# A change to a kernel

A Trainium2 kernel in raw Bass. Each change is traced through the code before it is run; then its result is given, and at the end why.

## The inputs

From the reference program:

~~~python
D_MODEL = 1024
BATCH = 1
SEQ = 1024
DEPTH = 1
CHUNK = 64
Q_BLOCK = 128
D_MIX = D_MODEL
GLA_WIDTH = D_MIX // 2
GLA_HEADS = 4
GLA_DV = GLA_WIDTH // GLA_HEADS
GLA_DK = GLA_DV // 2
GLA_LOWRANK = 16
GLA_TAU = 16.0
DIFF_WIDTH = D_MIX - GLA_WIDTH
DIFF_HEADS = 4
DIFF_DV = DIFF_WIDTH // DIFF_HEADS
DIFF_DQK = DIFF_DV // 2
ROPE_DIM = DIFF_DQK // 4
ROPE_THETA = 500000.0
MEM_LEN = 256
CROSS_HEADS = 4
CROSS_DH = D_MODEL // CROSS_HEADS
EPS = 1e-6
GLA_QK = GLA_HEADS * GLA_DK
DIFF_QK = DIFF_HEADS * 2 * DIFF_DQK
IN_SPLITS = (GLA_QK, GLA_QK, GLA_WIDTH, GLA_WIDTH, GLA_LOWRANK,
             DIFF_QK, DIFF_QK, DIFF_WIDTH, DIFF_WIDTH)
D_IN = 2 * GLA_QK + 2 * GLA_WIDTH + GLA_LOWRANK + 2 * DIFF_QK + 2 * DIFF_WIDTH
kernel_name = "hybrid_gla_diffattn_parallel_heads"
_drawn_inputs = setup_inputs
def setup_inputs(seed: int = 0) -> dict:
    key = jax.random.key(seed)
    ks = jax.random.split(key, 24)
    f32 = jnp.float32
    nrm = lambda k, shape, scale: jax.random.normal(k, shape, f32) * scale
    x = jax.random.normal(ks[0], (BATCH, SEQ, D_MODEL), f32)
    mem = jax.random.normal(ks[1], (BATCH, MEM_LEN, D_MODEL), f32)
    start = jax.random.randint(ks[2], (BATCH, 1), 0, 1024, dtype=jnp.int32)
    positions = (start + jnp.arange(SEQ, dtype=jnp.int32)[None, :]).astype(jnp.int32)
    return {
        "x": x,
        "mem": mem,
        "positions": positions,
        "norm_mix_w": 1.0 + nrm(ks[3], (DEPTH, D_MODEL), 0.02),
        "w_in": nrm(ks[4], (DEPTH, D_MODEL, D_IN), D_MODEL ** -0.5),
        "w_alpha2": nrm(ks[5], (DEPTH, GLA_LOWRANK, GLA_QK), GLA_LOWRANK ** -0.5),
        "b_alpha2": nrm(ks[6], (DEPTH, GLA_QK), 0.1),
        "gla_norm_w": 1.0 + nrm(ks[7], (DEPTH, GLA_DV), 0.02),
        "lam_q1": nrm(ks[8], (DEPTH, DIFF_DQK), 0.1),
        "lam_k1": nrm(ks[9], (DEPTH, DIFF_DQK), 0.1),
        "lam_q2": nrm(ks[10], (DEPTH, DIFF_DQK), 0.1),
        "lam_k2": nrm(ks[11], (DEPTH, DIFF_DQK), 0.1),
        "diff_norm_w": 1.0 + nrm(ks[12], (DEPTH, DIFF_DV), 0.02),
        "w_out": nrm(ks[13], (DEPTH, D_MIX, D_MODEL), D_MIX ** -0.5),
        "norm_cross_w": 1.0 + nrm(ks[14], (DEPTH, D_MODEL), 0.02),
        "norm_mem_w": 1.0 + nrm(ks[15], (DEPTH, D_MODEL), 0.02),
        "w_cq": nrm(ks[16], (DEPTH, D_MODEL, D_MODEL), D_MODEL ** -0.5),
        "w_ckv": nrm(ks[17], (DEPTH, D_MODEL, 2 * D_MODEL), D_MODEL ** -0.5),
        "w_co": nrm(ks[18], (DEPTH, D_MODEL, D_MODEL), D_MODEL ** -0.5),
        "final_norm_w": 1.0 + nrm(ks[19], (D_MODEL,), 0.02),
    }
def setup_inputs(seed=0):
    import zlib
    import numpy as np
    out = dict(_drawn_inputs(seed))
    spreads = {}
    factors = {'norm_mix_w': 3.011,
     'b_alpha2': 3.294,
     'gla_norm_w': 7.163,
     'lam_k1': 8.0,
     'lam_q2': 8.0,
     'diff_norm_w': 8.0,
     'norm_cross_w': 8.0,
     'norm_mem_w': 8.0,
     'final_norm_w': 2.838}
    for name, (base, spread) in spreads.items():
        noise = np.random.default_rng([zlib.crc32(name.encode()), seed]).standard_normal(out[name].shape)
        drawn = base * np.exp(spread * noise) if base else spread * noise
        out[name] = __import__('jax').numpy.asarray(drawn.astype(out[name].dtype))
    for name, factor in factors.items():
        out[name] = (out[name] * factor).astype(out[name].dtype)
    return out
~~~

## The kernel

This version passes the check below. Parts that the changes do not touch are left out, as marked.

~~~python
import math
from contextlib import ExitStack
import numpy as np
from concourse import mybir
F32 = mybir.dt.float32
F32R = mybir.dt.float32r
BF16 = mybir.dt.bfloat16
I32 = mybir.dt.int32
U32 = mybir.dt.uint32
ALU = mybir.AluOpType
ACT = mybir.ActivationFunctionType
AX = mybir.AxisListType
P = 128
S, D, M = 1024, 1024, 256
TT, KT, MT = S // P, D // P, M // P
EPS = 1e-6
CH = 64
GH, GDK, GDV, RANK = 4, 64, 128, 16
DH_N, DQK, DV = 4, 64, 128
XH, XD = 4, 256
ROPE, THETA = 16, 500000.0
LAM_INIT = 0.8 - 0.6 * math.exp(0.0)
NPAIR = GH // 2
NCH = S // CH
GLA_STEPS, DIFF_STEPS = NPAIR * TT, DH_N * TT
NEG = -1e30
C_GQ, C_GK, C_GV, C_GG, C_GA, C_DQ = 0, 256, 512, 1024, 1536, 1552
WC = 512
# ... lines 29 to 35 stand in the diff
    GROUPS += [("cq", 0), ("cq", 1), ("co", 0), ("co", 1)]
def group_stages():
    use = [[("G0", n, c) for n in range(2) for c in range(4)]]
    use += [[("proj", p * TT + t) for t in range(TT)] for p in range(NPAIR)]
    use += [[("proj", GLA_STEPS + h * TT + t) for t in range(TT)] for h in range(DH_N)]
    use += [[("K", 4 * g + c) for c in range(4)] for g in range(2)]
    use += [[("V", g, m) for m in range(MT)] for g in range(2)]
    use += [[("X", g, t) for t in range(TT)] for g in range(2)]
    for half in range(2):
        use += [[("Q", half, 2 * g + c // 2, c % 2) for c in range(4)] for g in range(2)]
# ... lines 46 to 52 stand in the diff
                plan.append(("sq", tiles[n]))
            if 1 <= n <= len(tiles):
# ... lines 55 to 69 stand in the diff
            plan.extend([("qk", s + 1), ("kdT", s + 1)])
# ... lines 71 to 130 stand in the diff
            plan.append(("C", half, 1, t))
            plan.append(("fin", 4 * half + t))
# ... lines 133 to 151 stand in the diff
NTH = {}
for _stage in PLAN:
    SEEN[_stage[0]] = SEEN.get(_stage[0], 0) + 1
    NTH[_stage] = SEEN[_stage[0]]
def at(kind, *which):
    return NTH[(kind, *which)]
def rings(kinds):
    out = {}
    for stage in PLAN:
        if stage[0] in kinds:
            out[stage] = len(out)
    return out
TR = rings({"TQK", "T", "MT", "HT", "PT"})
PJ = rings({"K", "V", "X", "Q", "O", "C"})
# ... lines 166 to 175 left out
def wait(eng, sem, value):
    if value > 0:
        eng.wait_ge(sem, value)
def build(nc, a, out):
    with ExitStack() as ctx:
        def sb(name, shape, dt=F32, stack=ctx):
            return stack.enter_context(nc.sbuf_tensor(name, shape, dt))
        def sem(name):
            return ctx.enter_context(nc.semaphore(name))
        bank0 = ctx.enter_context(nc.psum_tensor("bank0", [P, 512], F32))
        bank1 = ctx.enter_context(nc.psum_tensor("bank1", [P, 512], F32))
        wide = ctx.enter_context(nc.psum_tensor("banks2to5", [P, 4, 512], F32))
        bank6 = ctx.enter_context(nc.psum_tensor("bank6", [P, 512], F32))
        bank7 = ctx.enter_context(nc.psum_tensor("bank7", [P, 512], F32))
        banks = [bank0[:, :], bank1[:, :]] + [wide[:, j, :] for j in range(4)] + [bank6[:, :], bank7[:, :]]
        actT_hi = sb("actT_hi", [P, KT, S], F32R)
        actT_lo = sb("actT_lo", [P, KT, S], F32R)
# ... lines 193 to 195 left out
        ident = sb("ident", [P, P])
# ... lines 197 to 199 left out
        nw_mix = sb("nw_mix", [P, KT])
# ... lines 201 to 214 left out
        rs_x = sb("rs_x", [P, 2 * TT])
# ... lines 216 to 222 left out
        neg_max = sb("neg_max", [P, 2, 2])
        neg_maxs = sb("neg_maxs", [P, 2, 2])
        exp_sum = sb("exp_sum", [P, 2, 2])
        inv_sum = sb("inv_sum", [P, 1])
# ... lines 227 to 232 stand in the diff
        memT_hi = sb("memT_hi", [P, KT, M], F32R, part1)
        memT_lo = sb("memT_lo", [P, KT, M], F32R, part1)
        gate = sb("gate", [P, 512], F32, part1)
# ... lines 236 to 245 left out
        zone_a = ExitStack()
        stage_in = sb("stage_in", [P, NSTAGE, D], F32, zone_a)
        g_u = sb("g_u", [P, NPAIR, 512], F32, zone_a)
# ... lines 249 to 259 stand in the diff
        pos_i = sb("pos_i", [P, TT], I32, zone_a)
        pos_f = sb("pos_f", [P, TT], F32, zone_a)
        ang = sb("ang", [P, TT, ROPE // 2], F32, zone_a)
        ang_k = sb("ang_k", [P, TT, ROPE // 2], I32, zone_a)
# ... lines 264 to 290 left out
        x_res = sb("x_res", [P, TT, D])
# ... lines 292 to 296 left out
        cq_lo = sb("cq_lo", [P, 2, 512], F32R)
        cpT_hi = sb("cpT_hi", [P, MT, 512], F32R)
        cpT_lo = sb("cpT_lo", [P, MT, 512], F32R)
# ... lines 300 to 305 stand in the diff
        d_mixg = [sem(f"gla_mix_stored{j}") for j in range(2)]
        d_mixd = [sem(f"diff_mix_stored{j}") for j in range(4)]
        d_tile = [sem(f"mixed_tile_loaded{j}") for j in range(2)]
        d_xres = [sem(f"residual_loaded{j}") for j in range(TT)]
        d_fw = sem("final_weights_loaded")
        d_out = sem("out_stored")
        pool_c = sem("pool_consts")
        dve_c = sem("dve_consts")
        act_c = sem("act_consts")
        dve_step = sem("dve_step")
        act_step = sem("act_step")
# ... lines 317 to 323 stand in the diff
        g0_pe, g0_dve = sem("gqk_pe"), sem("gqk_done")
        prep_dve = sem("gla_zeros")
        qk_act, qk_dve = sem("gla_qk_hi"), sem("gla_qk_lo")
        kd_pe, kd_act, kd_dve = sem("kendT_pe"), sem("kendT_hi"), sem("kendT_lo")
        pj_pe, pj_act, pj_dve = sem("proj_pe"), sem("proj_act"), sem("proj_dve")
        sc_pe, sc_cp, sc_act, sc_dve = sem("gla_scores_pe"), sem("gla_masked"), sem("gla_scores_hi"), sem("gla_scores_lo")
        kv_pe, st_dve, st_act, stl_dve = sem("gla_kv_pe"), sem("state_ready"), sem("state_hi"), sem("state_lo")
        o_pe, o_act, o_dve, o_pool, of_dve = (sem(n) for n in (
            "gla_out_pe", "gla_out_squares", "gla_out_var", "gla_out_rsqrt", "gla_out_done"))
        ring_pe, ring_act, ring_dve = sem("turned_pe"), sem("turned_hi"), sem("turned_lo")
        s_pe, s_max, s_act, s_dve = sem("scores_pe"), sem("scores_max"), sem("scores_exp"), sem("maps_combined")
# ... lines 335 to 341 stand in the diff
        w_of = {n: a[n][0].rearrange("(k p) n -> k p n", p=P) for n in ("w_out", "w_cq", "w_ckv", "w_co")}
        def weight_tile(n):
            kind, *which = GROUPS[n // KT]
            k = n % KT
# ... lines 346 to 350 left out
            if kind == "diff":
                four = w_in[k, :, C_DQ:C_DQ + 2048].rearrange("p (j c) -> p j c", j=4)
# ... lines 353 to 363 left out
        def cols(t, n=1):
            return slice(t * P, (t + n) * P)
# ... lines 366 to 368 left out
        def ring_job(stage):
# ... lines 370 to 381 left out
            t, kk = w
# ... lines 383 to 385 left out
        def late_job(stage):
# ... lines 387 to 393 left out
            if kind == "Q":
                return cq_hi[:, w[2], :], cq_lo[:, w[2], :], ps, XD ** -0.5
            d = 2 * w[1] + w[2]
            return actT_hi[:, d, 512:1024], actT_lo[:, d, 512:1024], ps, None
# ... lines 398 to 404 stand in the diff
            def load_weight(n):
                if n < len(GROUPS) * KT:
                    src, _ = weight_tile(n)
                    dst = w_raw[:, n % NRAW, :]
                    if len(src.shape) == 3:
# ... lines 410 to 416 stand in the diff
                (nw_head[:, 0:1], a["gla_norm_w"][0].rearrange("(p o) -> p o", o=1)),
# ... lines 418 to 432 stand in the diff
                if kind == "tr" and w[1] == 1 and w[0] + NSTAGE < TT + MT:
                    sp.wait_ge(tr_pe, at("tr", w[0], 1))
                    load_input(w[0] + NSTAGE)
                elif kind == "w":
                    if w[0] + NRAW < len(GROUPS) * KT:
                        sp.wait_ge(w_dve, w[0] + 1)
                        load_weight(w[0] + NRAW)
                elif kind == "ofin":
                    s = w[0]
                    p, t = divmod(s, TT)
                    sp.wait_ge(of_dve, at("ofin", s))
                    sp.dma_start(mixed[cols(t), 256 * p:256 * p + 256],
                                 mix_out[:, 256 * (s % 2):256 * (s % 2) + 256]).then_inc(d_mixg[s % 2], 16)
                elif kind == "pvfin":
                    i = w[0]
                    h, t = divmod(i, TT)
                    sp.wait_ge(pf_dve, at("pvfin", i))
# ... lines 450 to 506 left out
        def _(act):
            steps = [0]
            def then_wait(ins):
                steps[0] += 1
                ins.then_inc(act_step, 1)
                act.wait_ge(act_step, steps[0])
# ... lines 513 to 519 left out
            def copy(dst, src, scale=1.0):
                return act.activation(dst, src, ACT.Copy, scale=scale)
            for stage in PLAN:
                kind, *w = stage
                if kind == "const":
                    act.wait_ge(dve_c, 2)
                    act.activation(sin2[:, :, :, :], ang2[:, :, :, :], ACT.Sin).then_inc(act_c, 1)
                    act.activation(lam_s[:, 2:4], lam_s[:, 0:2], ACT.Exp).then_inc(act_c, 1)
# ... lines 528 to 531 left out
                elif kind == "scale":
                    t = w[0]
                    act.wait_ge(rs_ok, at("sq", t))
                    copy(stage_in[:, t % NSTAGE, :], stage_in[:, t % NSTAGE, :],
                         rs_in[:, t:t + 1]).then_inc(scaled, 1)
                elif kind == "tr":
                    hi, _ = input_dest(*w)
                    act.wait_ge(tr_pe, at(*stage))
                    ps = banks[w[1]].rearrange("p (j c) -> p j c", j=4)
                    copy(hi, ps).then_inc(tr_act, 1)
                elif kind == "w":
                    n = w[0]
# ... lines 544 to 549 stand in the diff
                    _, scale = weight_tile(n)
                    copy(w_hi[:, n % NW, :], w_raw[:, n % NRAW, :],
                         1.0 if scale is None else scale).then_inc(w_act, 1)
                elif kind == "gate":
# ... lines 554 to 561 left out
                    then_wait(act.activation(g_l[:, :, :], g_u[:, :, :], ACT.Abs))
                    then_wait(act.activation(g_l[:, :, :], g_l[:, :, :], ACT.Exp, scale=-1.0))
                    act.activation(g_l[:, :, :], g_l[:, :, :], ACT.Ln, bias=1.0).then_inc(ls_act, 1)
                    c = slice(512 * n, 512 * n + 512)
                    act.wait_ge(gG_dve, n + 1)
                    act.activation(q_dec[:, :, c], g_l[:, :, :], ACT.Exp, scale=1.0 / 16).then_inc(ge_act, 1)
# ... lines 568 to 596 left out
                elif kind == "sc":
# ... lines 598 to 601 left out
                    copy(sc_hi[:, :, :], sc_f[:, :, :]).then_inc(sc_act, 1)
                elif kind == "kv":
                    s = w[0]
                    for n in new_states(s):
# ... lines 606 to 608 left out
                        copy(st_hi[:, n % 4, :], state[:, n % 2, :]).then_inc(st_act, 1)
# ... lines 610 to 614 left out
                elif kind == "proj":
                    s = w[0]
                    i = s - GLA_STEPS
                    act.wait_ge(pj_pe, s + 1)
                    if i >= 2:
# ... lines 620 to 629 stand in the diff
                elif kind in ("TQK", "T", "MT", "HT", "PT"):
                    act.wait_ge(ring_pe, TR[stage] + 1)
                    if stage == ("TQK", 0):
                        act.wait_ge(qk_dve, GLA_STEPS)
                        act.wait_ge(kd_pe, GLA_STEPS)
                    elif kind == "TQK":
                        act.wait_ge(s_pe, w[0])
                    elif stage == ("T", 0, 0):
                        act.wait_ge(of_dve, GLA_STEPS)
                    elif kind == "T":
                        act.wait_ge(pv_pe, w[0])
                    elif kind == "MT":
                        act.wait_ge(pj_pe, GLA_STEPS + DIFF_STEPS)
                    elif kind == "HT":
                        act.wait_ge(pr_pe, PJ[("X", 1, w[0])] + 1 if w[0] < 4 else PJ[("Q", 0, 3, 1)] + 1)
                    elif w[1] or w[0]:
                        prev = ("O", w[0], w[1] - 1, 1) if w[1] else ("O", 0, XH - 1, 1)
                        act.wait_ge(pr_pe, PJ[prev] + 1)
                    hi, _, ps = ring_job(stage)
                    copy(hi, ps).then_inc(ring_act, 1)
                elif kind == "S":
# ... lines 651 to 655 left out
                    for m in range(2):
                        last = act.activation(
                            prob[:, m, 0:n], wide[:, 2 * m:2 * m + 2, :].rearrange("p j c -> p (j c)")[:, 0:n],
                            ACT.Exp, scale=DQK ** -0.5, bias=neg_maxs[:, i % 2, m:m + 1],
                            accum_out=exp_sum[:, i % 2, m:m + 1])
                    last.then_inc(s_act, 1)
                elif kind == "PV":
                    i = w[0]
                    act.wait_ge(pv_pe, i + 1)
                    square(bank1[:, 0:P], sq_o[:, i % 2, 0:1], pv_act, i + 1)
                elif kind in ("Ke", "V", "Q", "O"):
                    job = ("K", w[0]) if kind == "Ke" else stage
                    act.wait_ge(pr_pe, PJ[job] + 1)
                    if stage == ("Ke", 0):
                        act.wait_ge(pf_dve, DIFF_STEPS)
                    if stage == ("O", 0, 0, 0):
                        act.wait_ge(pr_pe, PJ[("X", 1, TT - 1)] + 1)
                    if stage == ("O", 1, 0, 0):
                        act.wait_ge(pr_pe, PJ[("C", 0, 1, 3)] + 1)
# ... lines 675 to 677 left out
                    hi, _, ps, scale = late_job(job)
                    copy(hi, ps, 1.0 if scale is None else scale).then_inc(pr_act, 1)
                elif kind == "nsq":
                    t = w[0]
# ... lines 682 to 708 stand in the diff
                    act.wait_ge(pr_dve, PJ[("C", t // 4, 1, t % 4)] + 1)
                    square(x_res[:, t, :], sq_x[:, TT + t:TT + t + 1], f_act, at("fin", t))
        @block.vector
        def _(dve):
            steps = [0]
            def then_wait(ins):
                steps[0] += 1
                ins.then_inc(dve_step, 1)
                dve.wait_ge(dve_step, steps[0])
            def lo_part(dst, src, hi, scale=None):
                if scale is None:
                    return dve.tensor_tensor(dst, src, hi.bitcast(F32), ALU.subtract)
                return dve.scalar_tensor_tensor(dst, src, scale, hi.bitcast(F32), ALU.mult, ALU.subtract)
            for stage in PLAN:
                kind, *w = stage
                if kind == "const":
# ... lines 725 to 748 left out
                    then_wait(dve.tensor_copy(ang2[:, 1, :, :], ang[:, :, :]))
                    for op, by in ((ALU.is_gt, math.pi), (ALU.is_lt, -math.pi)):
                        then_wait(dve.tensor_scalar(ang_w[:, :, :, :], ang2[:, :, :, :], by, None, op))
                        then_wait(dve.scalar_tensor_tensor(ang2[:, :, :, :], ang_w[:, :, :, :], -2 * by,
                                                           ang2[:, :, :, :], ALU.mult, ALU.add))
                    dve.tensor_scalar(ang2[:, :, :, :], ang2[:, :, :, :], 3.1415925, -3.1415925,
                                      ALU.min, ALU.max).then_inc(dve_c, 1)
# ... lines 756 to 760 left out
                    dve.tensor_copy(rope_s[:, :, h:ROPE], sin2[:, 1, :, :]).then_inc(dve_c, 1)
                    dve.tensor_scalar(scale_out[:, 0:1], nw_head[:, 0:1], 0.5, None, ALU.mult)
                    dve.tensor_scalar(scale_out[:, 1:2], nw_head[:, 1:2], 0.5 * (1.0 - LAM_INIT), None,
                                      ALU.mult).then_inc(dve_c, 1)
                    dve.wait_ge(act_c, 2)
                    then_wait(dve.scalar_tensor_tensor(neg_lam[:, :], lam_s[:, 3:4], -LAM_INIT, lam_s[:, 2:3],
# ... lines 767 to 774 stand in the diff
                    dve.tensor_scalar(var_in[:, t:t + 1], sq_in[:, t:t + 1], 1.0 / D, EPS,
                                      ALU.mult, ALU.add).then_inc(var_ok, 1)
                elif kind == "tr":
                    hi, lo = input_dest(*w)
                    dve.wait_ge(tr_act, at(*stage))
                    lo_part(lo, banks[w[1]].rearrange("p (j c) -> p j c", j=4), hi).then_inc(tr_dve, 1)
                elif kind == "w":
                    n = w[0]
                    dve.wait_ge(w_act, n + 1)
                    _, scale = weight_tile(n)
                    lo_part(w_lo[:, n % NW, :], w_raw[:, n % NRAW, :], w_hi[:, n % NW, :],
# ... lines 786 to 796 stand in the diff
                    then_wait(dve.scalar_tensor_tensor(g_u[:, :, :], g_u[:, :, :], 0.0, g_l[:, :, :],
                                                       ALU.min, ALU.subtract))
                    for p in range(NPAIR):
# ... lines 800 to 810 left out
                elif kind == "G0e":
# ... lines 812 to 817 left out
                    if c < NPAIR:
                        dve.scalar_tensor_tensor(q_dec[:, c, t], ps, GDK ** -0.5, q_dec[:, c, t],
                                                 ALU.mult, ALU.mult).then_inc(g0_dve, 1)
                    else:
                        p = c - NPAIR
# ... lines 823 to 828 stand in the diff
                    dve.wait_ge(ga_pe, 2)
                    for b in (q_hi, q_lo):
                        dve.memset(b[:, :, 1:3, :].bitcast(F32), 0.0)
                    dve.memset(sc_f[:, :, :], 0.0).then_inc(prep_dve, 1)
                    dve.wait_ge(prep_dve, 1)
                elif kind == "qk":
# ... lines 835 to 839 left out
                    lo_part(k_lo[:, s % 2, :], k_inv[:, p, cols(t)], k_hi[:, s % 2, :]).then_inc(qk_dve, 1)
                elif kind == "kdT":
                    s = w[0]
                    dve.wait_ge(kd_act, s + 1)
                    lo_part(ke_lo[:, s % 2, :], bank1[:, 0:P], ke_hi[:, s % 2, :]).then_inc(kd_dve, 1)
# ... lines 845 to 955 left out
                elif kind in ("Ke", "V", "Q", "O"):
                    job = ("K", w[0]) if kind == "Ke" else stage
                    hi, lo, ps, scale = late_job(job)
                    dve.wait_ge(pr_act, SPLIT[stage] + 1)
                    lo_part(lo, ps, hi, scale).then_inc(pr_dve, 1)
                elif kind in ("X", "C"):
                    g, t = w[-2], w[-1] + (4 * w[0] if kind == "C" else 0)
                    dve.wait_ge(pr_pe, PJ[stage] + 1)
# ... lines 964 to 967 left out
                    dve.tensor_tensor(x_res[:, t, c], ps, x_res[:, t, c], ALU.add).then_inc(pr_dve, 1)
                elif kind == "nsq":
                    t = w[0]
                    dve.wait_ge(n_act, at("nsq", t))
                    dve.tensor_scalar(var_x[:, t:t + 1], sq_x[:, t:t + 1], 1.0 / D, EPS,
                                      ALU.mult, ALU.add).then_inc(n_dve, 1)
# ... lines 974 to 980 stand in the diff
                    pr = tile_a[:, :].rearrange("p (j c) -> p j c", c=M)
                    dve.tensor_tensor(pr, pr, x_inv[:, :].unsqueeze(2).to_broadcast([P, 4, M]),
                                      ALU.mult).then_inc(x_dve, 1)
                elif kind == "fin":
# ... lines 985 to 987 left out
                    dve.tensor_scalar(var_x[:, c], sq_x[:, c], 1.0 / D, EPS, ALU.mult, ALU.add).then_inc(f_dve, 1)
                    dve.wait_ge(d_fw, 16)
                    dve.wait_ge(f_pool, at("fin", t))
                    dve.scalar_tensor_tensor(x_res[:, t, :], x_res[:, t, :], rs_x[:, c], tile_b[:, :],
                                             ALU.mult, ALU.mult).then_inc(fo_dve, 1)
        @block.tensor
        def _(pe):
            def mm3(dst, l_hi, l_lo, r_hi, r_lo, start, stop):
                pe.matmul(dst, l_hi, r_hi, start=start, stop=False)
                pe.matmul(dst, l_hi, r_lo, start=False, stop=False)
                return pe.matmul(dst, l_lo, r_hi, start=False, stop=stop)
            def project(stage, dst, stationary, moving):
                g = GROUP_OF[stage]
                for k in range(KT):
                    n = g * KT + k
                    if stage in FIRST_USE:
                        pe.wait_ge(w_dve, n + 1)
                    slot = n % NW
                    l_hi, l_lo = stationary(k, slot)
                    r_hi, r_lo = moving(k, slot)
                    last = mm3(dst, l_hi, l_lo, r_hi, r_lo, k == 0, k == KT - 1)
                    if stage in LAST_USE:
                        last.then_inc(w_used, 1)
                return last
            def signal(ins, stage, sem_done):
                if stage in LAST_USE:
                    pe.wait_ge(w_used, (GROUP_OF[stage] + 1) * KT)
# ... lines 1015 to 1019 left out
            def activations(c):
                return lambda k, slot: (actT_hi[:, k, c], actT_lo[:, k, c])
            def memory_tokens(c):
                return lambda k, slot: (memT_hi[:, k, c], memT_lo[:, k, c])
            def late_bank(stage):
                wait(pe, pr_dve, PJ[stage] - 3)
                return banks[PJ_BANKS[PJ[stage] % 4]]
            def turn(stage, parts):
                wait(pe, ring_dve, TR[stage] - 1)
                ps = banks[6 + TR[stage] % 2]
                for j, src in enumerate(parts):
                    last = pe.transpose(ps[:, cols(j)], src, ident[:, :])
# ... lines 1032 to 1039 stand in the diff
                    wait(pe, tr_dve, at(*stage) - 2)
                    for j in range(4):
                        last = pe.transpose(banks[kk][:, cols(j)], stage_in[:, t % NSTAGE, cols(4 * kk + j)],
                                            ident[:, :])
                    last.then_inc(tr_pe, 1)
                elif kind == "ga":
                    n = w[0]
# ... lines 1047 to 1067 stand in the diff
                elif kind == "G0":
                    n, c = w
                    g0 = 4 * n + c
                    pe.wait_ge(tr_dve, at("tr", 4 * n + 3, 1))
                    wait(pe, g0_dve, g0 - 3)
                    last = project(stage, banks[4 + g0 % 4], weights(P * c), activations(slice(512 * n, 512 * n + 512)))
                    signal(last, stage, g0_pe)
                elif kind == "kdT":
                    s = w[0]
# ... lines 1077 to 1088 stand in the diff
                elif kind == "sc":
                    s = w[0]
                    pe.wait_ge(qk_dve, s + 1)
                    wait(pe, sc_cp, s)
# ... lines 1093 to 1175 left out
                elif kind == "PV":
                    i = w[0]
                    t = i % TT
                    pe.wait_ge(ring_dve, TR[("T", i, t // 4)] + 1)
                    wait(pe, pf_dve, i)
                    if i == 0:
                        pe.wait_ge(kd_dve, GLA_STEPS)
                    for b in range(t + 1):
                        v = (i - t + b) % NV
                        last = mm3(bank1[:, 0:P], prT_hi[:, b, :], prT_lo[:, b, :],
                                   dv_hi[:, v, :], dv_lo[:, v, :], b == 0, b == t)
                    last.then_inc(pv_pe, 1)
                elif kind == "K":
# ... lines 1189 to 1194 stand in the diff
                    last = project(stage, ps[:, 0:M], weights(P * (w[0] % 4)), memory_tokens(slice(0, M)))
                    signal(last, stage, pr_pe)
                elif kind == "V":
                    last = project(stage, late_bank(stage), memory_tokens(cols(w[1])),
                                   lambda k, slot: (w_hi[:, slot, :], w_lo[:, slot, :]))
                    signal(last, stage, pr_pe)
                elif kind == "MT":
                    t, kk = w
                    pe.wait_ge(d_tile[t % 2], 16 * (t // 2 + 1))
                    turn(stage, [(tile_a, tile_b)[t % 2][:, cols(4 * kk + j)] for j in range(4)])
                elif kind == "X":
                    g, t = w
                    if g == 0:
                        pe.wait_ge(ring_dve, TR[("MT", t, 1)] + 1)
                    last = project(stage, late_bank(stage), activations(cols(t)),
                                   lambda k, slot: (w_hi[:, slot, :], w_lo[:, slot, :]))
# ... lines 1211 to 1218 stand in the diff
                    last = project(stage, late_bank(stage), weights(P * (2 * (h % 2) + d)),
                                   activations(slice(0, 512)))
                    signal(last, stage, pr_pe)
                elif kind == "SC":
                    half, h = w
                    pe.wait_ge(pr_dve, PJ[("Q", half, h, 1)] + 1)
                    wait(pe, x_act, at(*stage) - 1)
# ... lines 1226 to 1231 left out
                elif kind == "PT":
                    half, h, m = w
                    pe.wait_ge(x_dve, at("soft", half, h))
                    turn(stage, [tile_a[:, M * t + P * m:M * t + P * m + P] for t in range(4)])
                elif kind == "O":
                    half, h, d = w
                    pe.wait_ge(ring_dve, TR[("PT", half, h, 1)] + 1)
                    ps = late_bank(stage)
                    c = slice(XD * h + P * d, XD * h + P * d + P)
                    for m in range(MT):
                        last = mm3(ps, cv_hi[:, m, c], cv_lo[:, m, c], cpT_hi[:, m, :], cpT_lo[:, m, :],
                                   m == 0, m == MT - 1)
# ... lines 1244 to 1251 stand in the diff
         "lam_q2", "lam_k2", "diff_norm_w", "w_out", "norm_cross_w", "norm_mem_w", "w_cq", "w_ckv", "w_co",
         "final_norm_w"]
def kernel(**inputs):
# ... lines 1255 to 1267 left out
~~~

## The check

Each version is built for the chip and then run in the instruction-level simulator with its race detector on. The run must end, and the outputs must be finite and agree with the reference within bounds. A version can fail by a data race, a semaphore race, a deadlock, NaN or inf, wrong values, a read of memory that it has not written, or a refusal by the build. The simulator fills memory that was never written with NaN and refuses most reads of bytes that still belong to an earlier tile. The race detector takes semaphore waits and drains, with what follows from them, as order. Queue order serves between TensorE's matmuls and transposes, except in the row-tile case below; on another engine it does not order a compute instruction's write after an earlier compute instruction's read, whatever the distance. It also counts as data races, when nothing orders them, two engines on one PSUM bank and 32-partition quadrant, reads included; two matmuls from different row tiles of one tiling mode into one bank and quadrant; and two Pool instructions in which different Q7 cores both read or both write the same 16 partitions, the cores being counted from each operand's start partition. A wait on an engine's compute instruction covers its earlier compute instructions. Most reads of SBUF or PSUM bytes last written under another tensor's name are refused, padding included.

## Change 1, to the kernel above

~~~diff
--- before.py
+++ after.py
@@ -29,7 +29,7 @@
 NW = 13
 NRAW = 4
 NSTAGE = 4
-NV = 10
+NV = 11
 GROUPS = [("gqk",)] + [("gla", p) for p in range(NPAIR)] + [("diff", h) for h in range(DH_N)]
 GROUPS += [("ck", 0), ("ck", 1), ("cv", 0), ("cv", 1), ("out", 0), ("out", 1)]
 for _half in range(2):
@@ -46,7 +46,7 @@
         use += [[("C", half, g, t) for t in range(TT // 2)] for g in range(2)]
     return use
 def stages():
-    plan = [("const",)]
+    plan = []
     def load(tiles):
         for n in range(len(tiles) + 2):
             if n < len(tiles):
@@ -55,15 +55,19 @@
                 plan.append(("scale", tiles[n - 1]))
             if n >= 2:
                 plan.extend(("tr", tiles[n - 2], kk) for kk in range(2))
-    for n in range(2):
-        load(list(range(4 * n, 4 * n + 4)))
-        plan.extend([("ga", n), ("G0", n, 0), ("gaT", n), ("G0", n, 1), ("z", n), ("gate", n)])
-        plan.extend([("G0", n, 2), ("G0", n, 3)])
-        if n == 1:
-            load([TT, TT + 1])
-        plan.extend(("G0e", n, c) for c in range(4))
+                if tiles[n - 2] == 0:
+                    plan.append(("const",))
+    load([0, 1, 2, 3])
+    plan.extend([("ga", 0), ("G0", 0, 0), ("z", 0), ("G0", 0, 1), ("gate", 0)])
+    load([4, 5, 6, 7])
+    plan.extend([("G0", 0, 2), ("G0", 0, 3)])
+    plan.extend(("G0e", 0, c) for c in range(4))
+    plan.extend([("ga", 1), ("G0", 1, 0), ("z", 1), ("G0", 1, 1), ("gate", 1)])
+    load([TT, TT + 1])
+    plan.extend([("G0", 1, 2), ("G0", 1, 3)])
+    plan.extend(("G0e", 1, c) for c in range(4))
     plan.append(("glaprep",))
-    plan.extend([("qk", 0), ("kdT", 0), ("proj", 0)])
+    plan.extend([("proj", 0), ("qk", 0), ("kdT", 0)])
     for s in range(GLA_STEPS):
         plan.extend([("sc", s), ("kv", s)])
         if s + 1 < GLA_STEPS:
@@ -71,60 +75,53 @@
         if s:
             plan.append(("ofin", s - 1))
         plan.extend([("proj", s + 1), ("o", s)])
-    plan.extend([("ofin", GLA_STEPS - 1), ("proj", GLA_STEPS + 1), ("TQK", 0)])
+    plan.extend([("proj", GLA_STEPS + 1), ("ofin", GLA_STEPS - 1), ("TQK", 0)])
     for i in range(DIFF_STEPS):
         plan.append(("S", i))
-        if i:
-            plan.append(("PV", i - 1))
+        if i >= 2:
+            plan.append(("pvfin", i - 2))
         if i + 1 < DIFF_STEPS:
             plan.append(("TQK", i + 1))
         plan.append(("comb", i))
-        if i:
-            plan.append(("pvfin", i - 1))
         if i + 2 < DIFF_STEPS:
             plan.append(("proj", GLA_STEPS + i + 2))
         if i == DIFF_STEPS - 1:
-            break
+            plan.append(("K", 0))
+        if i:
+            plan.append(("PV", i - 1))
         plan.extend(("T", i, g) for g in range(i % TT // 4 + 1))
     last = DIFF_STEPS - 1
-    plan.extend([("K", 0), ("K", 1), ("T", last, 0), ("T", last, 1), ("K", 2)])
-    plan.extend([("PV", last), ("pvfin", last), ("K", 3), ("Ke", 0), ("Ke", 1), ("Ke", 2), ("Ke", 3)])
-    for c in range(4, 8):
-        plan.extend([("K", c), ("Ke", c)])
-    plan.extend([("loadm", 0), ("loadm", 1)])
-    for g in range(2):
-        for m in range(MT):
-            plan.append(("V", g, m))
-    plan.extend(("loadx", t) for t in range(TT))
+    plan.extend([("pvfin", last - 1), ("K", 1), ("K", 2), ("PV", last), ("Ke", 0), ("pvfin", last)])
+    plan.extend([("loadm", 0), ("loadm", 1), ("K", 3), ("Ke", 1), ("Ke", 2), ("Ke", 3)])
+    fill = [[("K", c), ("Ke", c)] for c in range(4, 8)] + [[("V", g, m)] for g in range(2) for m in range(MT)]
     for t in range(TT):
+        plan.extend(fill[t])
         plan.extend(("MT", t, kk) for kk in range(2))
         if t + 2 < TT:
             plan.append(("loadm", t + 2))
+    plan.extend(("loadx", t) for t in range(TT))
     plan.append(("loadw",))
-    def norm_half(half, between=None):
-        for t in range(4):
-            plan.append(("nsq", 4 * half + t))
-            plan.append(("nscale", 4 * half + t))
-            if between:
-                between(t)
-            plan.extend(("HT", 4 * half + t, kk) for kk in range(2))
     for t in range(TT):
         plan.append(("X", 0, t))
-    for t in range(4):
-        plan.append(("X", 1, t))
-    norm_half(0, lambda t: plan.append(("X", 1, 4 + t)))
+    for t in range(TT):
+        plan.extend([("X", 1, t), ("nsq", t)])
+        if 1 <= t <= 4:
+            plan.extend(("HT", t - 1, kk) for kk in range(2))
     for half in range(2):
-        plan.extend([("Q", half, 0, 0), ("Q", half, 0, 1)])
-        for h in range(XH):
-            plan.append(("SC", half, h))
+        plan.extend([("Q", half, 0, 0), ("Q", half, 0, 1), ("SC", half, 0), ("Q", half, 1, 0),
+                     ("soft", half, 0), ("Q", half, 1, 1)])
+        turned = [("HT", t, kk) for t in range(4, TT) for kk in range(2)] if half == 0 else []
+        for h in range(1, XH):
+            plan.extend([("SC", half, h), ("PT", half, h - 1, 0), ("PT", half, h - 1, 1)])
             if h + 1 < XH:
-                plan.append(("Q", half, h + 1, 0))
-            plan.append(("soft", half, h))
-            if h + 1 < XH:
-                plan.append(("Q", half, h + 1, 1))
-            plan.extend([("PT", half, h, 0), ("PT", half, h, 1), ("O", half, h, 0), ("O", half, h, 1)])
-        if half == 0:
-            norm_half(1)
+                plan.extend([("Q", half, h + 1, 0), ("soft", half, h)])
+                plan.extend([("O", half, h - 1, 0), ("O", half, h - 1, 1), ("Q", half, h + 1, 1)])
+            else:
+                plan.extend(turned[:4])
+                plan.append(("soft", half, h))
+                plan.extend([("O", half, h - 1, 0), ("O", half, h - 1, 1)])
+                plan.extend(turned[4:])
+        plan.extend([("PT", half, XH - 1, 0), ("PT", half, XH - 1, 1), ("O", half, XH - 1, 0), ("O", half, XH - 1, 1)])
         for t in range(4):
             plan.append(("C", half, 0, t))
         for t in range(4):
@@ -133,19 +130,34 @@
     return plan
 def with_weights(plan):
     use = group_stages()
+    place = {stage: n for n, stage in enumerate(plan)}
+    def behind(stage):
+        n = place[stage]
+        if stage[0] == "proj":
+            ends = ("o",) if stage[1] <= GLA_STEPS else ("T",)
+            while n + 1 < len(plan) and not (plan[n][0] in ends and plan[n + 1][0] not in ends):
+                n += 1
+        elif stage[0] == "Q" and stage[2] % 2 == stage[3] == 1:
+            while plan[n][0] != "PT":
+                n += 1
+            n += 1
+        return plan[n]
     after = {}
     for g in range(1, len(use)):
         before = use[g - 1]
+        early = NW - KT
         for k in range(KT):
-            early = k < NW - KT
-            where = before[min(2 * k + 1, len(before) - 1)] if early else before[-1]
-            after.setdefault(where, []).append(("w", g * KT + k))
+            where = before[(k + 1) * len(before) // (early + 1)] if k < early and len(before) > 4 else (
+                before[min(k // 2, len(before) - 2)] if k < early else before[-1])
+            after.setdefault(behind(where), []).append(("w", g * KT + k))
     for k in range(KT):
         after.setdefault(("tr", k // 2, 1), []).append(("w", k))
     out = []
     for stage in plan:
         out.append(stage)
-        out.extend(after.get(stage, []))
+        out.extend(sorted(after.get(stage, [])))
+    order = [stage[1] for stage in out if stage[0] == "w"]
+    assert order == sorted(order)
     return out
 PLAN = with_weights(stages())
 SEEN = {}
@@ -227,6 +239,7 @@
         map_ratio = sb("map_ratio", [P, 1])
         eps_sum = sb("eps_sum", [P, 2])
         x_negmax = sb("x_negmax", [P, 4])
+        x_negmaxs = sb("x_negmaxs", [P, 4])
         x_sum = sb("x_sum", [P, 4])
         x_inv = sb("x_inv", [P, 4])
         part1 = ExitStack()
@@ -249,11 +262,9 @@
         g_l = sb("g_l", [P, NPAIR, 512], F32, zone_a)
         g_keep = sb("g_keep", [P, 512], F32, zone_a)
         ga_raw = sb("ga_raw", [P, KT, RANK], F32, zone_a)
-        ga_hi = sb("ga_hi", [P, KT, RANK], F32R, zone_a)
-        ga_lo = sb("ga_lo", [P, KT, RANK], F32R, zone_a)
-        ga_tok = sb("ga_tok", [P, 4, RANK], F32, zone_a)
-        gaT = sb("gaT", [RANK, 512], F32, zone_a)
-        wa2 = sb("wa2", [RANK, GH * GDK], F32, zone_a)
+        ga_both = sb("ga_both", [P, KT, P], F32R, zone_a)
+        gaT = sb("gaT", [2 * RANK, 512], F32, zone_a)
+        wa2 = sb("wa2", [2 * RANK, GH * GDK], F32, zone_a)
         lam_in = sb("lam_in", [P, 4, DQK], F32, zone_a)
         lam_pr = sb("lam_pr", [P, 2, DQK], F32, zone_a)
         lam_s = sb("lam_s", [P, 4], F32, zone_a)
@@ -300,6 +311,7 @@
         tile_a = sb("tile_a", [P, D])
         tile_b = sb("tile_b", [P, D])
         mixed = nc.dram_tensor("mixed", (S, D), F32, kind="Internal").ap()
+        d_norm = sem("norm_weights_loaded")
         d_const = sem("consts_loaded")
         d_stage = [sem(f"input_tile_loaded{j}") for j in range(NSTAGE)]
         d_raw = [sem(f"weight_loaded{j}") for j in range(NRAW)]
@@ -317,7 +329,7 @@
         sq_sum, var_ok, rs_ok, scaled = sem("in_squares"), sem("in_var"), sem("in_rsqrt"), sem("in_scaled")
         tr_pe, tr_act, tr_dve = sem("inT_pe"), sem("inT_hi"), sem("inT_lo")
         w_act, w_dve, w_used = sem("w_hi_ready"), sem("w_lo_ready"), sem("w_used")
-        ga_pe, ga_dve, gaT_pe, gaT_dve = sem("ga_pe"), sem("ga_copied"), sem("gaT_pe"), sem("gaT_copied")
+        ga_pe, ga_dve = sem("gaT_pe"), sem("gaT_copied")
         z_pe, z_act, ls_act, gG_dve, gD_dve, ge_act, ge_dve = (sem(n) for n in (
             "gate_logits_pe", "gate_logits_read", "log_term_ready", "gate_cumsum", "gate_to_end",
             "gate_exps", "gate_decay"))
@@ -335,7 +347,7 @@
         pv_pe, pv_act, pv_dve, pv_pool, pf_dve = (sem(n) for n in (
             "pv_pe", "pv_squares", "pv_var", "pv_rsqrt", "pv_done"))
         pr_pe, pr_act, pr_dve = sem("late_proj_pe"), sem("late_proj_hi"), sem("late_proj_done")
-        n_act, n_dve, n_pool, ns_act = sem("res_squares"), sem("res_var"), sem("res_rsqrt"), sem("res_scaled")
+        n_act, n_dve, n_pool = sem("res_squares"), sem("res_var"), sem("res_rsqrt")
         x_pe, x_max, x_act, x_dve = sem("cross_pe"), sem("cross_max"), sem("cross_exp"), sem("cross_probs")
         f_act, f_dve, f_pool, fo_dve = sem("fin_squares"), sem("fin_var"), sem("fin_rsqrt"), sem("fin_out")
         w_in = a["w_in"][0].rearrange("(k p) n -> k p n", p=P)
@@ -398,7 +410,6 @@
         block = ctx.enter_context(nc.Block())
         @block.sync
         def _(sp):
-            sp.dma_start(nw_mix[:, :], a["norm_mix_w"][0].rearrange("(k p) -> p k", p=P)).then_inc(d_const, 16)
             def load_input(t):
                 src = a["x"][0, cols(t), :] if t < TT else a["mem"][0, cols(t - TT), :]
                 sp.dma_start(stage_in[:, t % NSTAGE, :], src).then_inc(d_stage[t % NSTAGE], 16)
@@ -410,7 +421,11 @@
                         dst = dst.rearrange("p (j c) -> p j c", j=src.shape[1])
                     sp.dma_start(dst, src).then_inc(d_raw[n % NRAW], 16)
             load_input(0)
+            sp.dma_start(nw_mix[:, :], a["norm_mix_w"][0].rearrange("(k p) -> p k", p=P)).then_inc(d_norm, 16)
             load_input(1)
+            load_weight(0)
+            load_weight(1)
+            load_input(2)
             for dst, src in (
                 (nw_cross[:, :], a["norm_cross_w"][0].rearrange("(k p) -> p k", p=P)),
                 (nw_mem[:, :], a["norm_mem_w"][0].rearrange("(k p) -> p k", p=P)),
@@ -418,15 +433,15 @@
                 (nw_head[:, 1:2], a["diff_norm_w"][0].rearrange("(p o) -> p o", o=1)),
                 (b_gate[:, :], a["b_alpha2"][0].rearrange("(k p) -> p k", p=P)),
                 (ga_raw[:, :, :], a["w_in"][0, :, C_GA:C_DQ].rearrange("(k p) r -> p k r", p=P)),
-                (wa2[:, :], a["w_alpha2"][0]),
+                (wa2[0:RANK, :], a["w_alpha2"][0]),
+                (wa2[RANK:2 * RANK, :], a["w_alpha2"][0]),
                 (pos_i[:, :], a["positions"][0].rearrange("(t p) -> p t", p=P)),
             ):
                 sp.dma_start(dst, src).then_inc(d_const, 16)
             for j, name in enumerate(("lam_q1", "lam_k1", "lam_q2", "lam_k2")):
                 sp.dma_start(lam_in[:, j, :], a[name].partition_broadcast(P)[:, 0, :]).then_inc(d_const, 16)
-            load_input(2)
             load_input(3)
-            for n in range(NRAW):
+            for n in range(2, NRAW):
                 load_weight(n)
             for stage in PLAN:
                 kind, *w = stage
@@ -544,6 +559,8 @@
                     act.wait_ge(d_raw[n % NRAW], 16 * (n // NRAW + 1))
                     wait(act, w_used, n - NW + 1)
                     if n == 0:
+                        act.wait_ge(d_norm, 16)
+                    if n == 7 * KT:
                         act.wait_ge(d_const, 16 * 13)
                     if n == 7 * KT + 2 * 2 * KT:
                         act.wait_ge(dve_c, 4)
@@ -620,10 +637,7 @@
                         act.wait_ge(ring_pe, TR[("TQK", i - 2)] + 1)
                     copy(qk_tok[:, i % 2, :, ROPE:DQK],
                          bank0[:, 0:256].rearrange("p (j c) -> p j c", j=4)[:, :, ROPE:DQK])
-                    if i >= NV:
-                        act.wait_ge(pv_pe, i - NV + 1)
-                    if i >= 3:
-                        act.wait_ge(pv_pe, i - 2)
+                    wait(act, pv_pe, i - NV + TT)
                     copy(dv_hi[:, i % NV, :], bank0[:, 256:384])
                     act.wait_ge(pj_dve, s)
                     act.activation(tanh_g[:, 0:P], bank0[:, 384:512], ACT.Tanh, scale=0.5).then_inc(pj_act, 1)
@@ -682,27 +696,19 @@
                     g = ("X", 1, t)
                     act.wait_ge(pr_dve, PJ[g] + 1)
                     square(x_res[:, t, :], sq_x[:, t:t + 1], n_act, at("nsq", t))
-                elif kind == "nscale":
-                    t = w[0]
-                    act.wait_ge(n_pool, at("nsq", t))
-                    if t == 0:
-                        act.wait_ge(ring_pe, TR[("MT", TT - 1, 1)] + 1)
-                    elif t == 4:
-                        act.wait_ge(ring_pe, TR[("PT", 0, XH - 1, 1)] + 1)
-                    else:
-                        act.wait_ge(ring_pe, TR[("HT", t - 1, 1)] + 1)
-                    copy(tile_a[:, :], x_res[:, t, :], rs_x[:, t:t + 1]).then_inc(ns_act, 1)
                 elif kind == "soft":
                     u = at("soft", *w)
                     act.wait_ge(x_max, u)
-                    if w[1]:
-                        act.wait_ge(ring_pe, TR[("PT", w[0], w[1] - 1, 1)] + 1)
+                    if u > 1:
+                        act.wait_ge(ring_pe, TR[("PT", *divmod(u - 2, XH), 1)] + 1)
                     else:
-                        act.wait_ge(ring_pe, TR[("HT", 4 * w[0] + 3, 1)] + 1)
+                        act.wait_ge(ring_pe, TR[("MT", TT - 2, 1)] + 1)
                     for j in range(4):
+                        t = 4 * w[0] + j
                         last = act.activation(
                             tile_a[:, M * j:M * j + M], wide[:, 2 + j // 2, M * (j % 2):M * (j % 2) + M],
-                            ACT.Exp, bias=x_negmax[:, j:j + 1], accum_out=x_sum[:, j:j + 1])
+                            ACT.Exp, scale=rs_x[:, t:t + 1], bias=x_negmaxs[:, j:j + 1],
+                            accum_out=x_sum[:, j:j + 1])
                     last.then_inc(x_act, 1)
                 elif kind == "fin":
                     t = w[0]
@@ -767,8 +773,10 @@
                                                        ALU.add, ALU.subtract))
                     then_wait(dve.tensor_tensor(ga_raw[:, :, :], ga_raw[:, :, :],
                                                 nw_mix[:, :].unsqueeze(2).to_broadcast([P, KT, RANK]), ALU.mult))
-                    then_wait(dve.tensor_copy(ga_hi[:, :, :], ga_raw[:, :, :]))
-                    lo_part(ga_lo[:, :, :], ga_raw[:, :, :], ga_hi[:, :, :]).then_inc(dve_c, 1)
+                    ga_hi, ga_lo = ga_both[:, :, 0:RANK], ga_both[:, :, RANK:2 * RANK]
+                    dve.memset(ga_both[:, :, 2 * RANK:P].bitcast(F32), 0.0)
+                    then_wait(dve.tensor_copy(ga_hi, ga_raw[:, :, :]))
+                    lo_part(ga_lo, ga_raw[:, :, :], ga_hi).then_inc(dve_c, 1)
                 elif kind == "sq":
                     t = w[0]
                     dve.wait_ge(sq_sum, at("sq", t))
@@ -786,11 +794,7 @@
                             scale).then_inc(w_dve, 1)
                 elif kind == "ga":
                     dve.wait_ge(ga_pe, at(*stage))
-                    dve.tensor_copy(ga_tok[:, :, :], banks[2][:, 0:4 * RANK].rearrange(
-                        "p (j c) -> p j c", j=4)).then_inc(ga_dve, 1)
-                elif kind == "gaT":
-                    dve.wait_ge(gaT_pe, at(*stage))
-                    dve.tensor_copy(gaT[:, :], banks[3][0:RANK, :]).then_inc(gaT_dve, 1)
+                    dve.tensor_copy(gaT[:, :], banks[3][0:2 * RANK, :]).then_inc(ga_dve, 1)
                 elif kind == "gate":
                     n = w[0]
                     dve.wait_ge(ls_act, n + 1)
@@ -823,6 +827,7 @@
                         dve.tensor_tensor(k_inv[:, p, t], ps, k_inv[:, p, t], ALU.mult)
                         dve.tensor_tensor(k_end[:, p, t], ps, k_end[:, p, t], ALU.mult).then_inc(g0_dve, 1)
                 elif kind == "glaprep":
+                    dve.wait_ge(pool_c, 6)
                     dve.wait_ge(tr_pe, at("tr", TT + 1, 1))
                     dve.wait_ge(tr_act, at("tr", TT + 1, 1))
                     dve.wait_ge(z_pe, 2)
@@ -974,7 +979,10 @@
                 elif kind == "SC":
                     dve.wait_ge(x_pe, at(*stage))
                     four = wide[:, 2:4, :].rearrange("p j (i c) -> p (j i) c", c=M)
-                    dve.tensor_reduce(x_negmax[:, :], four, AX.X, ALU.max, negate=True).then_inc(x_max, 1)
+                    then_wait(dve.tensor_reduce(x_negmax[:, :], four, AX.X, ALU.max, negate=True))
+                    rs = rs_x[:, 4 * w[0]:4 * w[0] + 4]
+                    dve.wait_ge(n_pool, at("nsq", 4 * w[0] + 3))
+                    dve.tensor_tensor(x_negmaxs[:, :], x_negmax[:, :], rs, ALU.mult).then_inc(x_max, 1)
                 elif kind == "soft":
                     dve.wait_ge(x_act, at(*stage))
                     then_wait(dve.reciprocal(x_inv[:, :], x_sum[:, :]))
@@ -1032,8 +1040,8 @@
                 last.then_inc(ring_pe, 1)
             for stage in PLAN:
                 kind, *w = stage
-                if kind == "const":
-                    pe.wait_ge(pool_c, 6)
+                if kind == "sq" and w[0] == 0:
+                    pe.wait_ge(pool_c, 4)
                 elif kind == "tr":
                     t, kk = w
                     pe.wait_ge(scaled, at("scale", t))
@@ -1047,21 +1055,14 @@
                     pe.wait_ge(dve_c, 5)
                     pe.wait_ge(tr_dve, at("tr", 4 * n + 3, 1))
                     wait(pe, z_act, n)
-                    for t in range(4 * n, 4 * n + 4):
-                        for k in range(KT):
-                            last = mm3(banks[2][:, RANK * (t % 4):RANK * (t % 4) + RANK],
-                                       actT_hi[:, k, cols(t)], actT_lo[:, k, cols(t)],
-                                       ga_hi[:, k, :], ga_lo[:, k, :], k == 0, k == KT - 1)
+                    c = slice(512 * n, 512 * n + 512)
+                    for k in range(KT):
+                        pe.matmul(banks[3], ga_both[:, k, :], actT_hi[:, k, c], start=k == 0, stop=False)
+                        last = pe.matmul(banks[3], ga_both[:, k, :], actT_lo[:, k, c], start=False, stop=k == KT - 1)
                     last.then_inc(ga_pe, 1)
-                elif kind == "gaT":
+                elif kind == "z":
                     n = w[0]
                     pe.wait_ge(ga_dve, n + 1)
-                    for j in range(4):
-                        last = pe.transpose(banks[3][0:RANK, cols(j)], ga_tok[:, j, :], ident[:, :])
-                    last.then_inc(gaT_pe, 1)
-                elif kind == "z":
-                    n = w[0]
-                    pe.wait_ge(gaT_dve, n + 1)
                     for p in range(NPAIR):
                         last = pe.matmul(banks[2 + p], wa2[:, cols(p)], gaT[:, :], start=True, stop=True)
                     last.then_inc(z_pe, 1)
@@ -1077,12 +1078,13 @@
                     p, t = divmod(s, TT)
                     if s == 0:
                         pe.wait_ge(g0_dve, 8)
-                        pe.wait_ge(tr_dve, at("tr", TT + 1, 1))
                     wait(pe, kd_dve, s)
                     pe.transpose(bank1[:, 0:P], k_end[:, p, cols(t)], ident[:, :]).then_inc(kd_pe, 1)
                 elif kind == "proj":
                     s = w[0]
                     wait(pe, pj_dve, s)
+                    if s == 0:
+                        pe.wait_ge(tr_dve, at("tr", TT + 1, 1))
                     last = project(stage, bank0[:, :], activations(cols(s % TT)),
                                    lambda k, slot: (w_hi[:, slot, :], w_lo[:, slot, :]))
                     signal(last, stage, pj_pe)
@@ -1189,6 +1191,7 @@
                     ps = late_bank(stage)
                     if w[0] == 0:
                         pe.wait_ge(s_act, DIFF_STEPS)
+                    if w[0] == 2:
                         pe.wait_ge(pj_dve, GLA_STEPS + DIFF_STEPS)
                     if w[0] == 3:
                         pe.wait_ge(pf_dve, DIFF_STEPS)
@@ -1211,8 +1214,8 @@
                     signal(last, stage, pr_pe)
                 elif kind == "HT":
                     t, kk = w
-                    pe.wait_ge(ns_act, at("nscale", t))
-                    turn(stage, [tile_a[:, cols(4 * kk + j)] for j in range(4)])
+                    pe.wait_ge(pr_dve, PJ[("X", 1, t)] + 1)
+                    turn(stage, [x_res[:, t, cols(4 * kk + j)] for j in range(4)])
                 elif kind == "Q":
                     half, h, d = w
                     pe.wait_ge(ring_dve, TR[("HT", 4 * half + 3, 1)] + 1)
@@ -1244,8 +1247,12 @@
                     last.then_inc(pr_pe, 1)
                 elif kind == "C":
                     half, g, t = w
-                    pe.wait_ge(pr_dve, PJ[("O", half, XH - 1, 1)] + 1)
-                    last = project(stage, late_bank(stage), activations(slice(512 + P * t, 640 + P * t)),
+                    pe.wait_ge(pr_dve, PJ[("O", half, XH - 2, 1)] + 1)
+                    def outputs(k, slot):
+                        if k == KT - 2:
+                            pe.wait_ge(pr_dve, PJ[("O", half, XH - 1, 1)] + 1)
+                        return actT_hi[:, k, 512 + P * t:640 + P * t], actT_lo[:, k, 512 + P * t:640 + P * t]
+                    last = project(stage, late_bank(stage), outputs,
                                    lambda k, slot: (w_hi[:, slot, :], w_lo[:, slot, :]))
                     signal(last, stage, pr_pe)
 NAMES = ["x", "mem", "positions", "norm_mix_w", "w_in", "w_alpha2", "b_alpha2", "gla_norm_w", "lam_q1", "lam_k1",
~~~

### Trace

1. Diff in order.
- `NV` 10→11: `dv_hi`/`dv_lo` gain a slot.
- `stages()`: `const` follows `("tr",0,1)`; the loads interleave with gating; `gaT` goes; `proj 0` precedes `qk 0`; `proj 17` precedes `ofin 15`; `pvfin` lags two steps; K/Ke/V/MT are reshuffled; `nscale` goes; HT, PT and O are re-spread.
- `with_weights`: new positions, `behind`, sorted lists.
- New `x_negmaxs`, `ga_both`, 32-row `gaT`/`wa2`; `ga_hi`, `ga_lo` and `ga_tok` are gone.
- New `d_norm`; removed `gaT_pe`, `gaT_dve`, `ns_act`.
- SP: DMA order. ACT: `d_norm` at w 0, `d_const` at w 56, a new `pv_pe` bound, softmax scale `rs_x`. DVE: `ga_both`, one `ga` copy, `pool_c` at glaprep, scaled maxima. PE: `pool_c` 4, wider ga matmul, moved `tr_dve` wait, K 2 wait, HT from `x_res`, C waits late.

2. `d_const` count. Listed transfers: nw_cross, nw_mem, two nw_head, b_gate, ga_raw, two wa2, pos_i = 9, plus 4 lam = 13. `16 * 13` still matches, since nw_mix left and a wa2 copy entered.

3. Does DVE `const` read `nw_mix` without `d_norm`? `("w",0)` and `("w",1)` attach to `("tr",0,1)`, whose own append comes before `const`. ACT at n == 0 executes `act.wait_ge(d_norm, 16)` and then increments `w_act`; DVE passes `dve.wait_ge(w_act, n + 1)` before `const`. The order follows from that chain.

4. Startup cycle? PE waits `pool_c` 4 at sq 0. If Pool makes its constants at `const`, it first serves sq 0, 1, 2, whose sums come from ACT before ACT's first `tr`. Neither sq needs PE. The Pool code is left out, so which constants are numbers 1 to 4 is not visible.

5. ga. `ga_both[:, k, :]` is [128,128]: columns 0:16 hi, 16:32 lo, 32:128 memset. The moving operand is 512 columns, and the output is one bank, fp32. The last `lo_part` increments `dve_c`, and a wait on it covers the memset. Rows 0:32 of bank 3 are copied to `gaT`; doubled `wa2` sums the hi and lo products over K=32. z then writes banks 2 and 3 after `ga_dve`; ga 1 waits `z_act` 1. Arithmetic and order hold.

6. G0 ring: g0 = 4 (G0 1,0) waits `g0_dve` ≥ 1, with the four `G0e 0` ahead of it on DVE. g0 = 7 waits ≥ 4, also available. Weight 13 needs `w_used` ≥ 1 and is placed after `G0 1,3`, the last use of group 0.

7. Weight places for the proj groups: indices 1, 2, 4, 5, 6, then 7. For diff 0, proj 17 and 18 both resolve to `T 0,0`, proj 20 to `T 2,0`, and proj 23 to `T 5,1`. Proj 24 comes at i = 6, after the last weight. For early k = 4 of group g+1 the need is `w_used` ≥ 8g, which group g-1 already gave.

8. V slots. Slot i%11 last held i-11, read at the latest by PV i-4. `wait(act, pv_pe, i - NV + TT)` is `pv_pe` ≥ i-3, so PV i-4 is done. For i = 11 that is 8, which ends head 0. At plan iteration i-2, PV i-4 was queued one iteration earlier, so nothing waits on itself.

9. Delayed pvfin: at DVE proj i+2, pvfin i-1 is still pending, so gates i-1 to i+2 are live, four of 128 columns. `gate` is [P, 512], which has room for four; its indexing is left out. PV i-1 on PE waits `pf_dve` ≥ i-1, given by pvfin i-2 at the start of that DVE iteration.

10. Tail of the diff attention. The plan after the loop is: pvfin 30, K 1, K 2, PV 31, **Ke 0, pvfin 31**, loadm 0, loadm 1, K 3, Ke 1 and so on. Previously it was PV 31, pvfin 31, K 3, Ke 0. Does anything in Ke 0 depend on pvfin 31?
ACT, unchanged: `if stage == ("Ke", 0): act.wait_ge(pf_dve, DIFF_STEPS)`, so `pf_dve` ≥ 32, before the copy that does `.then_inc(pr_act, 1)`.

11. Who supplies the 32nd increment? SP uses `sp.wait_ge(pf_dve, at("pvfin", i))`, and at("pvfin", 31) = 32, so the semaphore counts one per pvfin stage. Its increment lies in the left-out DVE lines, but PE's `wait(pe, pf_dve, i)` and that SP wait fix the counting. Before pvfin 31 the value is 31.

12. DVE walks the same PLAN. At Ke 0 it executes `dve.wait_ge(pr_act, SPLIT[stage] + 1)`. `SPLIT` is left out, but Ke 0 is the first split stage in the plan, and any index from zero makes the wait at least 1. `pr_act` is incremented by ACT only from Ke 0 onward, so it is 0. DVE therefore cannot reach pvfin 31.

13. The cycle: ACT at Ke 0 waits for `pf_dve` 32 from DVE; DVE at Ke 0 waits for `pr_act` 1 from ACT. Could w stages between them break it? Weights 64 to 68 attach to K 0, K 1 and K 2, ahead of Ke 0, and none increments either semaphore. The Trainium skill's architecture page gives each engine its own instruction stream, synchronised only through semaphores, so DVE cannot pass its wait. PE stops at K 3 on `pf_dve` 32 as well.

14. Remaining places. HT reads unscaled `x_res`, and Q reads what HT turned into `actT_hi` and `actT_lo`; `rs_x` is applied in the exponent and to the maxima. It is positive, so the row max stays the max. First soft waits MT 6 on `tile_a`, the last user of that tile (MT 7 is `tile_b`). C's late wait covers k = 6, 7, the outputs of head 3. HT 4-7 turning before Q 1,0,0 stays in ring order. None of these is reached.

15. Weighing. The ACT/DVE cycle at Ke 0 holds on every schedule, rests on two printed waits and the printed plan order, and stops the run before cross attention. No certain race is visible ahead of it; the unseen Pool constants and gate indexing are only possibilities. The forecast is a hang.

Verdict before the run: it deadlocks (chance of passing: 3 in 100).

### Result

The version deadlocked.

~~~text
DeadlockException: Deadlock detected!
simulate(): machine quiescent with 54 timeline(s) still parked — deadlock:
  core 0 I-2106: parked on SemWait { wait: SyncWait { sync_type: semaphore, id: 187, ant_name: Some("pv_done"), wait_mode: sem_ge_imm, wait_value: Some(32), wait_reg: None }, receive_overhead_ns: 8 }
  core 0 I-319: parked on SemWait { wait: SyncWait { sync_type: semaphore, id: 187, ant_name: Some("pv_done"), wait_mode: sem_ge_imm, wait_value: Some(32), wait_reg: None }, receive_overhead_ns: 0 }
  core 0 I-4534: parked on SemWait { wait: SyncWait { sync_type: semaphore, id: 189, ant_name: Some("late_proj_hi"), wait_mode: sem_ge_imm, wait_value: Some(1), wait_reg: None }, receive_overhead_ns: 7 }
  core 0 I-687: parked on SemWait { wait: SyncWait { sync_type: semaphore, id: 192, ant_name: Some("res_var"), wait_mode: sem_ge_imm, wait_value: Some(1), wait_reg: None }, receive_overhead_ns: 35 }
[cut]
~~~

## Trying a fix

Steps 10 to 13 found it: `pv_done` waiting for 32 is `pf_dve`, and `late_proj_hi` waiting for 1 is DVE at Ke 0, which stands before the pvfin 31 that ACT needs. The repair puts pvfin 31 first and keeps ACT's buffer guard. The message is cut.

~~~diff
--- before.py
+++ after.py
@@ -92,5 +92,5 @@
         plan.extend(("T", i, g) for g in range(i % TT // 4 + 1))
     last = DIFF_STEPS - 1
-    plan.extend([("pvfin", last - 1), ("K", 1), ("K", 2), ("PV", last), ("Ke", 0), ("pvfin", last)])
+    plan.extend([("pvfin", last - 1), ("K", 1), ("K", 2), ("PV", last), ("pvfin", last), ("Ke", 0)])
     plan.extend([("loadm", 0), ("loadm", 1), ("K", 3), ("Ke", 1), ("Ke", 2), ("Ke", 3)])
     fill = [[("K", c), ("Ke", c)] for c in range(4, 8)] + [[("V", g, m)] for g in range(2) for m in range(MT)]
~~~

PV 31 precedes K 3 on PE and needs only pvfin 30, so DVE can finish pvfin 31 and raise `pf_dve` to 32. ACT then passes Ke 0 and PE passes K 3; K 4 needs only the first `pr_dve`. No count or space changes. The remaining risk is a race or wrong value in the reordered cross attention, which the deadlock kept from running, or in left-out waits. A pass is more likely than not. Chance of passing: 77 in 100.

The patched version passed the check.

The run confirms the cause: with `("pvfin", last)` before `("Ke", 0)` the check passes; the patched version was not run on a chip. The patch cures the fault and gives up no overlap that could run. Ke 0 could also stand just before Ke 1. "needs only pvfin 30" omits PV 31's `ring_dve` wait, and "needs only the first `pr_dve`" omits K 4's `w_dve` waits. "Buffer guard" guesses at left-out lines.

## Why change 1 failed

The deciding rule comes from the code's waits, together with the Trainium skill's architecture page: engines run their own instruction streams and synchronise only through semaphores, so two crossed waits never end. Before the change, `("pvfin", last)` stood ahead of `("Ke", 0)` in the plan. A chip would hang too, since the skill's page on hangs names unsatisfiable semaphore waits as a cause; not run there.

The trace in hindsight. The forecast was right, by the real cause. Steps 10 to 13 decided it, and they hold.

Step 12 rested on the left-out `SPLIT`; the parked `late_proj_hi` wait for 1 settles it. Step 11 inferred the left-out pvfin increment; the parked `pv_done` waits for 32 fit it. Step 4's unseen Pool constants and step 9's unseen gate indexing stayed open. The patched version keeps both arrangements and passes the check, so neither fails there.

To carry over. When stages of a shared plan are reordered, take each engine's waits at and around the moved stages and check that no needed increment stands behind a wait that itself needs, directly or through other engines, something the waiting engine does only after its own wait.
